# A change to a kernel

A Trainium2 kernel in Tile for eight cores. Each change is traced through the code before it is run; then its result is given, and at the end why.

## The inputs

From the reference program:

~~~python
D_MODEL = 4096
BATCH = 1
SEQ = 256
DEPTH = 1
D_MIX = D_MODEL
D_POOL = D_MIX // 4
D_ATTN = D_MIX // 2
D_SSM = D_MIX - D_POOL - D_ATTN
POOL_WINDOWS = (2, 4, 8, 16)
N_POOL_GROUPS = len(POOL_WINDOWS)
POOL_GROUP = D_POOL // N_POOL_GROUPS
HEAD_DIM = 128
N_HEADS = D_ATTN // HEAD_DIM
Q_BLOCK = 128
SSM_GROUP = 16
N_SSM_GROUPS = D_SSM // SSM_GROUP
SSM_STATE = 64
D_IN = 2 * D_POOL + 4 * D_ATTN + 2 * D_SSM
EPS = 1e-6
kernel_name = "hybrid_pool_stickbreak_s5_parallel"
_SPLIT_SIZES = (D_POOL, D_POOL, D_ATTN, D_ATTN, D_ATTN, D_ATTN, D_SSM, D_SSM)
_SPLIT_OFFSETS = tuple(int(v) for v in np.cumsum(_SPLIT_SIZES)[:-1])
_drawn_inputs = setup_float32
def setup_float32(seed: int = 0) -> dict:
    key = jax.random.key(0)
    ks = jax.random.split(key, 20)
    f32 = jnp.float32
    nrm = lambda k, shape, s: jax.random.normal(k, shape, f32) * s
    n_idx = jnp.arange(SSM_STATE, dtype=f32)
    return {
        "x": jax.random.normal(ks[0], (BATCH, SEQ, D_MODEL), f32),
        "ln_g": 1.0 + nrm(ks[1], (DEPTH, D_MODEL), 0.02),
        "w_in": nrm(ks[2], (DEPTH, D_MODEL, D_IN), D_MODEL ** -0.5),
        "w_pool": nrm(ks[3], (DEPTH, N_POOL_GROUPS, POOL_GROUP, POOL_GROUP), POOL_GROUP ** -0.5),
        "pool_scale": 1.0 + nrm(ks[4], (DEPTH, D_POOL), 0.1),
        "lam_re": -0.5 + nrm(ks[5], (DEPTH, N_SSM_GROUPS, SSM_STATE), 0.01),
        "lam_im": math.pi * n_idx + nrm(ks[6], (DEPTH, N_SSM_GROUPS, SSM_STATE), 0.01),
        "log_dt": jax.random.uniform(ks[7], (DEPTH, N_SSM_GROUPS), f32,
                                     math.log(1e-3), math.log(1e-1)),
        "b_re": nrm(ks[8], (DEPTH, N_SSM_GROUPS, SSM_STATE, SSM_GROUP), (2 * SSM_GROUP) ** -0.5),
        "b_im": nrm(ks[9], (DEPTH, N_SSM_GROUPS, SSM_STATE, SSM_GROUP), (2 * SSM_GROUP) ** -0.5),
        "c_re": nrm(ks[10], (DEPTH, N_SSM_GROUPS, SSM_GROUP, SSM_STATE), (2 * SSM_STATE) ** -0.5),
        "c_im": nrm(ks[11], (DEPTH, N_SSM_GROUPS, SSM_GROUP, SSM_STATE), (2 * SSM_STATE) ** -0.5),
        "d_skip": nrm(ks[12], (DEPTH, D_SSM), 1.0),
        "w_glu": nrm(ks[13], (DEPTH, D_SSM, 2 * D_SSM), D_SSM ** -0.5),
        "b_glu": nrm(ks[14], (DEPTH, 2 * D_SSM), 0.01),
        "branch_g": 1.0 + nrm(ks[15], (DEPTH, D_MIX), 0.02),
        "w_out": nrm(ks[16], (DEPTH, D_MIX, D_MODEL), (2 * DEPTH * D_MIX) ** -0.5),
        "final_g": 1.0 + nrm(ks[17], (D_MODEL,), 0.02),
    }
def setup_float32(seed=0):
    import zlib
    import numpy as np
    out = dict(_drawn_inputs(seed))
    spreads = {}
    factors = {'ln_g': 4.689,
     'pool_scale': 2.977,
     'lam_re': 64.0,
     'lam_im': 41.112,
     'log_dt': 41.944,
     'b_re': 57.328,
     'b_im': 57.784,
     'c_re': 58.176,
     'c_im': 58.624,
     'b_glu': 29.004,
     'branch_g': 20.529,
     'final_g': 8.168}
    for name, (base, spread) in spreads.items():
        noise = np.random.default_rng([zlib.crc32(name.encode()), seed]).standard_normal(out[name].shape)
        drawn = base * np.exp(spread * noise) if base else spread * noise
        out[name] = __import__('jax').numpy.asarray(drawn.astype(out[name].dtype))
    for name, factor in factors.items():
        out[name] = (out[name] * factor).astype(out[name].dtype)
    return out
def setup_inputs():
    return {k: jnp.asarray(v).astype(jnp.bfloat16) for k, v in setup_float32(0).items()}
~~~

## The kernel

This version passes the check below. Parts that the changes do not touch are left out, as marked.

~~~python
import numpy as np
import ml_dtypes
from contextlib import ExitStack
from concourse import bass, mybir, replica_groups
from concourse.libnrt import PhysicalAddress, get_dma_mask_from_physical
N_CORES = 8
EPS = 1e-6
ACT = mybir.ActivationFunctionType
ALU = mybir.AluOpType
AX = mybir.AxisListType
BF = mybir.dt.bfloat16
F32 = mybir.dt.float32
EN = mybir.EngineType
SHARD = ("core_a", "core_b", "hbm")
PAIRED = ("core_b", "hbm", "core_a")
def blk(c):
    return 2 * (c % 4) + c // 4
def input_shard_spec():
    return {
        "w_out": (None, None, SHARD),
        "pool_scale": (None, PAIRED),
        "d_skip": (None, PAIRED),
# ... lines 23 to 32 left out
def _consts():
    i = np.arange(128)
    parity = np.stack([((i // 16) % 2 == 0), ((i // 16) % 2 == 1)], axis=1).astype(np.float32)
    band = np.zeros((4, 256, 256), np.float32)
    for g, w in enumerate((2, 4, 8, 16)):
        for l in range(256):
            lo = max(0, l - w + 1)
            band[g, lo : l + 1, l] = 1.0 / min(l + 1, w)
            band[g, l, l] -= 1.0
    return parity.astype(ml_dtypes.bfloat16), band.astype(ml_dtypes.bfloat16)
class Peers:
    def __init__(self, arm):
        self.arm = arm
        self.rank = arm.logical % N_CORES
        self.base = arm.logical - self.rank
    def phys(self, rank):
        return replica_groups.logical_to_physical_core_id(self.base + rank, self.arm.node_id_4)
    def send(self, cc, rank, out, in_, sem):
        dst = self.phys(rank)
        pa = PhysicalAddress.from_phys(dst, node_id=self.arm.node_id_4)
        cc.remote_dma(out, in_, remote_sem=sem, pid=pa.pnc, routing_id=pa.rid,
                      dma_engine_mask=get_dma_mask_from_physical(self.arm.pa.phys, dst))
    def inc(self, src, dst):
        return bin(get_dma_mask_from_physical(self.phys(src), self.phys(dst))).count("1")
def kernel(tc, ins, outs):
    nc = tc.nc
    V, S, G, T, SP = nc.vector, nc.scalar, nc.gpsimd, nc.tensor, nc.sync
# ... lines 60 to 62 left out
    groups = [list(range(N_CORES))]
    x = ins["x"]
    w_in = ins["w_in"]
    with ExitStack() as es:
        pool = es.enter_context(tc.sbuf_pool(name="sb", bufs=1))
        psA = es.enter_context(tc.psum_pool(name="psA", bufs=3))
        psT = es.enter_context(tc.psum_pool(name="psT", bufs=2))
        psM = es.enter_context(tc.psum_pool(name="psM", bufs=3))
        es.enter_context(tc.manual_schedule(engines={EN.PE, EN.DVE, EN.Activation, EN.Pool}))
        def sb(shape, dt, name):
            return pool.tile(shape, dt, name=name, tag=name)
        def acc(name):
            return psA.tile([128, 512], F32, name=name, tag="acc")
        def misc(name):
            return psM.tile([128, 512], F32, name=name, tag="misc")
        def tps(name):
            return psT.tile([128, 1024], BF, name=name, tag="tp")
        def tpf(name):
            return psT.tile([128, 512], F32, name=name, tag="tp")
        m1 = sb([128, 256], BF, "m1")
        xsl = sb([128, 2, 2, 128], BF, "xsl")
        xsw = sb([128, 2, 2, 128], BF, "xsw")
        pl = sb([128, 256], BF, "pl")
        psw = sb([128, 2, 256], BF, "psw")
        r1 = sb([128, 8, 256], BF, "r1")
        m2 = sb([128, 256 + 6], F32, "m2")
        r2 = sb([128, 8, 256 + 6], F32, "r2")
        m2b = m2[:, 0:256].bitcast(BF)
        r2b = r2[:].bitcast(BF)
        m3 = [sb([128, 256], BF, f"m3{h}") for h in range(2)]
        gsl = sb([128, 2, 256], BF, "gsl")
        gsw = sb([128, 2, 256], BF, "gsw")
        m4 = [sb([128, 258], F32, f"m4{t}") for t in range(2)]
        xn = pool.tile([128, 2, 4096], BF, name="xn", tag="xn")
        xv = x[0].rearrange("(t p) d -> p t d", p=128)
        def load_x(j):
            SP.dma_start(out=xn[:, :, j * 512:(j + 1) * 512], in_=xv[:, :, j * 512:(j + 1) * 512])
        load_x(0)
        apid = S.partition_id()
        lrows = sb([32, 128], BF, "lrows")
        SP.dma_start(out=lrows[:], in_=ins["ln_g"][0].rearrange("(r c) -> r c", c=128))
        pid = SP.partition_id()
        pblk = (pid % 4) * 2 + pid // 4
        identt = sb([128, 128], BF, "identt")
        ident = identt[:]
        G.memset(ident, 0.0)
        G.affine_select(out=ident, in_=ident, pattern=[[-1, 128]], compare_op=ALU.not_equal, fill=1.0, base=0, channel_multiplier=1)
        rows = sb([10, 128], BF, "rows")
        G.dma_start(out=rows[0:4, :], in_=ins["lam_re"][0].rearrange("(j q) p -> j (q p)", q=2))
        G.dma_start(out=rows[4:8, :], in_=ins["lam_im"][0].rearrange("(j q) p -> j (q p)", q=2))
        ldt = sb([4, 2], BF, "ldt")
        G.dma_start(out=ldt[:], in_=ins["log_dt"][0].rearrange("(j q) -> j q", q=2))
        G.dma_start(out=rows[8:9, :], in_=ins["pool_scale"][:, :])
        G.dma_start(out=rows[9:10, :], in_=ins["d_skip"][:, :])
        tim = sb([128, 256], F32, "tim")
        G.iota(tim[:], [[1, 256]], base=0, channel_multiplier=0, allow_small_or_imprecise_dtypes=True)
# ... lines 119 to 125 left out
        G.dma_start(out=parity[:], in_=const_d[:, :])
# ... lines 127 to 131 left out
        eye32 = sb([128, 128], F32, "eye32")
        G.tensor_copy(eye32[:], ident)
        def triangle(out, inside, fill, above):
            G.memset(out, inside)
            sign = 1 if above else -1
            G.affine_select(out=out, in_=out, pattern=[[sign, 128]], compare_op=ALU.is_gt if above else ALU.is_ge,
                            fill=fill, base=0, channel_multiplier=-sign)
# ... lines 139 to 147 left out
        ang = pool.tile([128, 4, 256], F32, name="ang", tag="ang")[:]
        kk = pool.tile([128, 4, 256], F32, name="kk", tag="kk")[:]
        paced = []
        def pace(inst, depth):
            if len(paced) >= depth:
                tc.add_manual_dep(inst.ins, paced[-depth].ins.name,
                                  mybir.DependencyInfo(mybir.DependencyClass.Sync, mybir.DependencyReason.DATA),
                                  reason="short DMA queues beside the exchanges")
            paced.append(inst)
        wt = {}
        wqk = pool.tile([128, 2, 32, 256], BF, name="wqk", tag="wqk")
        def load_w(name, first, width, chunk):
            t = wqk[:, "qk".index(name)] if name in ("q", "k") else (
                pool.tile([128, 32, 256], BF, name="w_" + name, tag="w256", bufs=2))
            wt[name] = t
            def one(c, eng=SP, first=first):
                return eng.dma_start(
                    out=t[:, c * chunk:(c + 1) * chunk, :],
                    in_=w_in[0, c * chunk * 128:(c + 1) * chunk * 128, bass.ds(first, width)]
                    .rearrange("(t p) n -> p t n", p=128),
                )
            return one
        def load_all(name, first, width, ch, depth):
            ld = load_w(name, first, width, ch)
            for j in range(32 // ch):
                pace(ld(j), depth)
# ... lines 174 to 180 left out
        for j in range(8):
            pace(lq(j), 4)
            pace(lk(j), 4)
            if j == 3:
                band = sb([128, 2, 256], BF, "band")
                SP.dma_start(out=band[:], in_=band_d[bass.ds(pid % 4, 1), :, :].rearrange("o (t p) l -> p (o t) l", p=128))
                rowsL = sb([6, 128], BF, "rowsL")
                SP.dma_start(out=rowsL[0:1, :], in_=ins["branch_g"][:, bass.ds(pblk * 128, 128)])
                SP.dma_start(out=rowsL[1:2, :], in_=ins["branch_g"][:, bass.ds(pblk * 128 + 3072, 128)])
                SP.dma_start(out=rowsL[2:4, :], in_=ins["branch_g"][0, bass.ds(pid * 256 + 1024, 256)].rearrange("(r c) -> r c", c=128))
                SP.dma_start(out=rowsL[4:5, :], in_=ins["b_glu"][:, bass.ds(pblk * 128, 128)])
                SP.dma_start(out=rowsL[5:6, :], in_=ins["b_glu"][:, bass.ds(pblk * 128 + 1024, 128)])
        load_all("v", pid * 256 + 6144, 256, 4, 4)
        load_all("g", (pid // 4) * (11264 - 1024) + (pid % 4) * 256 + 1024, 256, 4, 6)
        wpool = sb([128, 2, 128], BF, "wpool")
        SP.dma_start(out=wpool[:], in_=ins["w_pool"][0, 0].rearrange("(t p) d -> p t d", p=128))
        wglu = sb([128, 8, 2, 128], BF, "wglu")
        for i in range(2):
            pace(SP.dma_start(out=wglu[:, :, i, :], in_=ins["w_glu"][0, :, bass.ds(pblk * 128 + 1024 * i, 128)].rearrange("(t p) n -> p t n", p=128)), 4)
        load_all("ag", pid * 256 + 8192, 256, 4, 4)
        fg = sb([128, 512], BF, "fg")
        SP.dma_start(out=fg[:], in_=ins["final_g"][:].partition_broadcast(128))
        wo = pool.tile([128, 32, 512], BF, name="wo", tag="wqk")
        wov = ins["w_out"][0].rearrange("(t p) n -> p t n", p=128)
        for first, step in ((0, 1), (4, 1), (24, 1), (28, 1), (8, 2), (16, 2), (9, 2), (17, 2)):
            for a in (first, first + 2 * step):
                kts = slice(a, a + step + 1, step)
                pace(SP.dma_start(out=wo[:, kts, :], in_=wov[:, kts, :]), 4)
        junkA = sb([128, 512], BF, "junkA")
        junkV = sb([128, 512], BF, "junkV")
        warmt = sb([128, 256], BF, "warmt")
        warm = warmt[:]
        V.memset(warm, 0.0)
        epsh = sb([128, 8], F32, "epsh")
        V.memset(epsh[:], -0.5)
        epsn = sb([128, 16], F32, "epsn")
        V.memset(epsn[:], EPS / 16)
        onesf = sb([128, 128], F32, "onesf")
        V.memset(onesf[:], 1.0)
        halfpi = sb([128, 1], F32, "halfpi")
        V.memset(halfpi[:], float(np.float32(np.pi / 2)))
        tload = sb([128, 1], F32, "tload")
        S.activation(tload[:], halfpi[:], ACT.Exp)
        ones1 = sb([128, 1], BF, "ones1")
        V.memset(ones1[:], 1.0)
        dpid = V.partition_id()
        wps = misc("warm")
        def warmup(n):
            for _ in range(n):
                T.matmul(wps[:, 0:256], warm[:, 0:128], warm, start=True, stop=True, skip_group_check=True)
        warmup(12)
        xT = sb([128, 32, 256], BF, "xT")
        ssx = sb([128, 2, 8], F32, "ssx")
        lng = sb([128, 32], F32, "lng")
        accX = acc("accX")
        def transposes(j):
            halves = [tps(f"xt{j}"), misc(f"xs{j}")[:].bitcast(BF)]
            if j == 0:
                lps = misc("lps")[:, 0:32].bitcast(BF)
                T.transpose(lps[:, 0:32], lrows[:, :], ident[0:32, 0:32])
                V.tensor_copy(lng[:], lps[:, 0:32])
            for i in range(4):
                for t in range(2):
                    T.transpose(halves[i // 2][:, (i % 2 * 2 + t) * 128:(i % 2 * 2 + t + 1) * 128],
                                xn[:, t, (j * 4 + i) * 128:(j * 4 + i + 1) * 128], ident)
            for i in range(2):
                kt = j * 4 + i
                V.tensor_scalar(xT[:, kt, :], halves[0][:, i * 256:(i + 1) * 256], lng[:, kt:kt + 1], None, ALU.mult)
                S.activation(xT[:, kt + 2, :], halves[1][:, i * 256:(i + 1) * 256], ACT.Copy, scale=lng[:, kt + 2:kt + 3])
        def squares(j):
            S.activation(junkA[:], xn[:, 0, j * 512:(j + 1) * 512], ACT.Square, accum_out=ssx[:, 0, j:j + 1])
            V.scalar_tensor_tensor(junkV[:], xn[:, 1, j * 512:(j + 1) * 512], 1.0, xn[:, 1, j * 512:(j + 1) * 512],
                                   ALU.mult, ALU.mult, accum_out=ssx[:, 1, j:j + 1])
        def pu(j):
            for i in range(4):
                kt = j * 4 + i
                for t in range(2):
                    T.matmul(accX[:, t * 256:(t + 1) * 256], xT[:, kt, t * 128:(t + 1) * 128], wt["pu"][:, kt, :],
                             start=(kt == 0 and t == 0), stop=(kt == 31), skip_group_check=True)
# ... lines 260 to 265 left out
        def s4(n):
            return sb([128, 4], F32, "s4" + n)[:]
        hx, th, f, k1, em, er, den, cr, ci, s1, c1, sn, cs, t1, t2 = (
            s4(n) for n in ("hx", "th", "f", "k1", "em", "er", "den", "cr", "ci", "s1", "c1", "sn", "cs", "t1", "t2"))
        MAGIC = 12582912.0
        TWO_PI = 2 * np.pi
        C1 = 6.28125
        C2 = float(np.float32(TWO_PI - C1))
        PI_S = 3.1415925
# ... lines 275 to 277 left out
        def s5_inputs(i):
            for q in range(2):
                V.tensor_copy(bnat[i][q * 64:(q + 1) * 64, :, q, :], bld[i][q * 64:(q + 1) * 64, :, :])
                V.tensor_scalar(cnat[i][:, q, :], cld[i][:], parity[:, q:q + 1], None, ALU.mult)
        def s5_columns(vps):
# ... lines 283 to 293 left out
            V.tensor_scalar(k1, k1, MAGIC, None, ALU.subtract)
            V.reciprocal(t2, t1)
            V.scalar_tensor_tensor(t1, k1, -C1, f, ALU.mult, ALU.add)
            V.scalar_tensor_tensor(em, th, 2.0, t2, ALU.mult, ALU.mult)
            V.scalar_tensor_tensor(t1, k1, -C2, t1, ALU.mult, ALU.add)
            V.tensor_scalar(er, em, 1.0, None, ALU.add)
            V.tensor_scalar(f, t1, 1.0 / TWO_PI, None, ALU.mult)
            S.activation(s1, f, ACT.Sin, scale=PI_S)
            S.activation(sn, f, ACT.Sin, scale=2 * PI_S)
        def s5_coef():
            V.scalar_tensor_tensor(c1, s1, -2.0, s1, ALU.mult, ALU.mult)
            V.tensor_tensor(t2, er, sn, ALU.mult)
            V.scalar_tensor_tensor(t1, c1, 1.0, em, ALU.add, ALU.mult)
            V.tensor_tensor(ci, t2, lr, ALU.mult)
            V.tensor_tensor(t1, t1, c1, ALU.add)
            V.tensor_tensor(cs, t2, li, ALU.mult)
            V.tensor_tensor(cr, t1, lr, ALU.mult)
            V.tensor_tensor(t2, t1, li, ALU.mult)
            V.tensor_tensor(cr, cr, cs, ALU.add)
            V.tensor_tensor(ci, ci, t2, ALU.subtract)
            V.tensor_tensor(cr, cr, den, ALU.mult)
            V.tensor_tensor(ci, ci, den, ALU.mult)
        xres = sb([128, 2, 512], BF, "xres")
        transposes(0)
        squares(0)
        warmup(3)
        pu(0)
        transposes(1)
        squares(1)
        for j in range(1, 8):
            if j < 7:
                transposes(j + 1)
                squares(j + 1)
            if j == 4:
                V.tensor_copy(rowsB[:].rearrange("j (q p) -> j q p", q=2), ldt[:, :, None].to_broadcast([4, 2, 64]))
            if j >= 6:
                s5_inputs(j - 6)
            pu(j)
        r3 = pool.tile([128, 8, 2, 256], BF, name="r3", tag="r3")
        exchanges = ExitStack()
        cc = exchanges.enter_context(tc.collective(replica_groups=groups, sems=7,
                                                   shared_outs=[r1[:], r2[:], r3[:], gsw[:], psw[:], xsw[:]]))
        e1, e2, e3a, e3b, eg, ep, ex = cc.sems
        accQ = acc("accQ")
        accK = acc("accK")
        def qk(lo, hi):
            for kt in range(lo, hi):
                for a, nm in ((accQ, "q"), (accK, "k")):
                    for h in range(2):
                        T.matmul(a[:, h * 256:(h + 1) * 256], wt[nm][:, kt, h * 128:(h + 1) * 128], xT[:, kt, :],
                                 start=(kt == 0 and h == 0), stop=(kt == 31), skip_group_check=True)
        ss2 = sb([128, 2], F32, "ss2")
        V.tensor_reduce(ss2[:], ssx[:], AX.X, ALU.add)
        rs = sb([128, 2], F32, "rs")
        ms2 = sb([128, 2], F32, "ms2")
        V.tensor_scalar(ms2[:], ss2[:], 1.0 / 4096, EPS, ALU.mult, ALU.add)
        G.tensor_tensor(rs[:], ms2[:], epsh[:, 0:2], ALU.pow)
        def halves_of(a, t):
            return a[:, t * 256:(t + 1) * 256].rearrange("p (h c) -> p h c", h=2)
        V.tensor_scalar(xsl[:, :, 0, :], halves_of(accX, 0), rs[:, 0:1], None, ALU.mult)
        S.activation(xsl[:, :, 1, :], halves_of(accX, 1), ACT.Copy, scale=rs[:, 1:2])
        for arm in tc.SwitchCoreId([EN.Pool]):
            me = Peers(arm)
            r, branch = me.rank, me.rank // 4
            for h in range(2):
                me.send(cc, r % 4 + 4 * h, xsw[:, branch], xsl[:, h], ex)
            cc.wait_inc(ex, me.inc(r % 4, r) + me.inc(r % 4 + 4, r), acquire=[xsw[:]])
        V.tensor_copy(xres[:], xn[:, :, bass.ds(dpid * 512, 512)])
        vps = misc("vps")[:, 0:32].bitcast(BF)
        T.transpose(vps[:, 0:10], rows[:, :], ident[0:10, 0:10])
        T.transpose(vps[:, 10:14], rowsB[:, :], ident[0:4, 0:4])
        s5_columns(vps)
        qk(0, 8)
        BT = sb([128, 2, 128], BF, "BT")
        CT = sb([128, 2, 128], F32, "CT")
# ... lines 369 to 374 left out
        for i in range(4):
            V.tensor_scalar(ang[:, i, :], tim[:], f[:, i:i + 1], None, ALU.mult)
        V.tensor_scalar(kk, ang, MAGIC, MAGIC, ALU.add, ALU.subtract)
        V.tensor_tensor(ang, ang, kk, ALU.subtract)
        qk(8, 10)
        uT = sb([128, 256], BF, "uT")
# ... lines 381 to 389 left out
        for arm in tc.SwitchCoreId([EN.Pool]):
            me = Peers(arm)
            r = me.rank
            for peer in (r % 4, r % 4 + 4):
                me.send(cc, peer, psw[:, r // 4, :], pl[:], ep)
            cc.wait_inc(ep, me.inc(r % 4, r) + me.inc(r % 4 + 4, r), acquire=[psw[:]])
        rsw = sb([128, 2, 128], F32, "rsw")
        for t in range(2):
# ... lines 398 to 411 left out
        ssm = pool.tile([128, 16, 2, 256], BF, name="ssm", tag="xn")
        states = {}
        def bu(j):
            bp = tpf(f"bu{j}")
            for i in range(2):
                T.matmul(bp[:, i * 256:(i + 1) * 256], BT[32 * j:32 * j + 32, i, :], uT[32 * j:32 * j + 32, :],
                         start=(i == 0), stop=True, skip_group_check=True)
            S.activation(ssm[:, j].rearrange("p i t -> p (i t)"), bp[:], ACT.Copy)
# ... lines 420 to 435 left out
        def yj(j):
            for i in range(2):
                T.matmul(yps[32 * j:32 * j + 32, 0:256], Cc[i][:, 32 * j:32 * j + 32], states[j][:, i, :],
                         start=(i == 0), stop=(i == 1), skip_group_check=True)
# ... lines 440 to 467 left out
        def vproj(lo, hi):
            for kt in range(lo, hi):
                for t in range(2):
                    T.matmul(accV[:, t * 256:(t + 1) * 256], xT[:, kt, t * 128:(t + 1) * 128], wt["v"][:, kt, :],
                             start=(kt == 0 and t == 0), stop=(kt == 31), skip_group_check=True)
# ... lines 473 to 487 left out
        for t in range(2):
            S.activation(v[:, t, :], accV[:, t * 256:(t + 1) * 256], ACT.Copy, scale=rs[:, t:t + 1])
        def proj_cm(a, name, h, lo, hi, first):
            for kt in range(lo, hi):
                T.matmul(a[:, h * 256:(h + 1) * 256], wt[name][:, kt, h * 128:(h + 1) * 128], xT[:, kt, :],
                         start=(kt == 0 and first), stop=(kt == 31), skip_group_check=True)
        with exchanges:
# ... lines 495 to 511 left out
            n = cc.remote_dma_broadcast_einops(r1[:], m1[:], remote_sem=e1, repeat="R p f -> S p R f")
            cc.wait_inc(e1, n, acquire=[r1[:]])
            proj_cm(accG, "g", 0, 14, 32, True)
            vpl = misc("vpl")[:, 0:8].bitcast(BF)
            T.transpose(vpl[:, 0:6], rowsL[:, :], ident[0:6, 0:6])
            vecL = sb([128, 6], F32, "vecL")
# ... lines 518 to 521 left out
            hbg = sb([128, 1], F32, "hbg")
            V.tensor_scalar(hbg[:], bg, 0.5, None, ALU.mult)
            yaps = tpf("yaps")
            for h in range(2):
                T.matmul(yaps[:, h * 256:(h + 1) * 256], v[:, 0, h * 128:(h + 1) * 128], wts[h][:, 0:256],
                         start=(h == 0), stop=False, skip_group_check=True)
                T.matmul(yaps[:, h * 256 + 128:(h + 1) * 256], v[:, 1, h * 128:(h + 1) * 128], wts[h][:, 256:384],
                         start=False, stop=True, skip_group_check=True)
            proj_cm(accG, "g", 1, 0, 32, False)
            yagl = pool.tile([128, 2, 2, 256], F32, name="yagl", tag="ang")
            yat, gl = yagl[:, 0], yagl[:, 1]
            V.tensor_copy(yat.rearrange("p h q -> p (h q)"), yaps[:])
            sqa = sb([128, 2, 256], BF, "sqa")
            S.activation(sqa[:], yat, ACT.Square)
            r4w = pool.tile([128, 2, 8, 258], F32, name="r4w", tag="w256", bufs=2)
            G.memset(r4w[:], 0.0)
            V.tensor_tensor(gl, accG[:].rearrange("p (h t) -> p h t", h=2), rsb[:, None, :].to_broadcast([128, 2, 256]), ALU.mult)
            S.activation(gsl[:], gl, ACT.Silu)
            for arm in tc.SwitchCoreId([EN.Pool]):
                me = Peers(arm)
                r, branch = me.rank, me.rank // 4
                for h in range(2):
                    me.send(cc, r % 4 + 4 * h, gsw[:, branch, :], gsl[:, h, :], eg)
                cc.wait_inc(eg, me.inc(r % 4, r) + me.inc(r % 4 + 4, r), acquire=[gsw[:]])
            mps = misc("mps")
            for i in range(2):
                T.matmul(mps[:, 0:256], wpool[:, i, :], psw[:, i, :], start=(i == 0), stop=(i == 1))
            ypl = sb([128, 256], F32, "ypl")
            V.tensor_scalar(ypl[:], mps[:, 0:256], pscale, None, ALU.mult)
            sqp = sb([128, 256], BF, "sqp")
            S.activation(sqp[:], ypl[:], ACT.Square)
            gps = misc("gps")
            for i in (1, 0):
                for r in range(8):
                    T.matmul(gps[:, i * 256:(i + 1) * 256], wglu[:, blk(r), i, :], r1[:, r, :],
                             start=(r == 0 and i == 1), stop=(r == 7), skip_group_check=True)
            sgt = sb([128, 256], F32, "sgt")
            S.activation(sgt[:], gps[:, 256:512], ACT.Tanh, scale=0.5, bias=hbg[:])
            V.tensor_scalar(sgt[:], sgt[:], 0.5, 0.5, ALU.mult, ALU.add)
            yss = sb([128, 256], F32, "yss")
            V.scalar_tensor_tensor(yss[:], gps[:, 0:256], bv, sgt[:], ALU.add, ALU.mult)
            sqs = sb([128, 256], BF, "sqs")
            S.activation(sqs[:], yss[:], ACT.Square)
            V.scalar_tensor_tensor(m2b[:, 0:256], ypl[:], g_pool, gsw[:, 0, :], ALU.mult, ALU.mult)
            V.scalar_tensor_tensor(m2b[:, 256:512], yss[:], g_ssm, gsw[:, 1, :], ALU.mult, ALU.mult)
            accA = [acc(f"accA{h}") for h in range(2)]
            def agate(h, lo, hi):
                for kt in range(lo, hi):
                    T.matmul(accA[h][:, 0:256], wt["ag"][:, kt, h * 128:(h + 1) * 128], xT[:, kt, :], start=(kt == 0), stop=(kt == 31))
            def agate_out(h):
                gla = pool.tile([128, 256], F32, name=f"gla{h}", tag="gla", bufs=2)
                V.tensor_tensor(gla[:], accA[h][:, 0:256], rsb[:], ALU.mult)
                sla = pool.tile([128, 256], F32, name=f"sla{h}", tag="sla", bufs=2)
                S.activation(sla[:], gla[:], ACT.Silu)
                V.scalar_tensor_tensor(m3[h][:], yat[:, h, :], g_attn[h], sla[:], ALU.mult, ALU.mult)
                return cc.remote_dma_broadcast_einops(r3[:, :, h, :], m3[h][:], remote_sem=(e3a, e3b)[h], repeat="R p f -> S p R f")
            agate(0, 0, 16)
            ssp = misc("ssp")
            for t in range(2):
                tsl = slice(t * 128, (t + 1) * 128)
                T.matmul(ssp[:, t * 3:t * 3 + 1], sqp[:, tsl], ones1[:], start=(t == 0), stop=True, skip_group_check=True)
                T.matmul(ssp[:, t * 3 + 1:t * 3 + 2], sqs[:, tsl], ones1[:], start=False, stop=True, skip_group_check=True)
                for h in range(2):
                    T.matmul(ssp[:, t * 3 + 2:t * 3 + 3], sqa[:, h, tsl], ones1[:], start=False, stop=(h == 1), skip_group_check=True)
            V.tensor_copy(m2[:, 256:262], ssp[:, 0:6])
            n2 = cc.remote_dma_broadcast_einops(r2[:], m2[:], remote_sem=e2, repeat="R p f -> S p R f")
            agate(0, 16, 32)
            n3a = agate_out(0)
            cc.wait_inc(e2, n2, acquire=[r2[:]])
            sst = sb([128, 6], F32, "sst")
            V.tensor_reduce(sst[:], r2[:, :, 256:262].rearrange("p r c -> p c r"), AX.X, ALU.add)
            scl = sb([128, 2, 3], F32, "scl")
            sstv = sst[:].rearrange("p (t b) -> p t b", t=2)
            V.tensor_scalar(scl[:, :, 0:2], sstv[:, :, 0:2], 1.0 / 1024, EPS, ALU.mult, ALU.add)
            V.tensor_scalar(scl[:, :, 2:3], sstv[:, :, 2:3], 1.0 / 2048, EPS, ALU.mult, ALU.add)
            bsc = sb([128, 6], F32, "bsc")
            agate(1, 0, 32)
            G.tensor_tensor(bsc[:], scl[:].rearrange("p t b -> p (t b)"), epsh[:, 0:6], ALU.pow)
            n3b = agate_out(1)
            cc.wait_inc(e3a, n3a, acquire=[r3[:, :, 0, :]])
            cc.wait_inc(e3b, n3b, acquire=[r3[:, :, 1, :]])
        r4 = [r4w[:, t] for t in range(2)]
        r4b = [r.bitcast(BF) for r in r4]
        fin2 = pool.tile([128, 2, 8, 512], BF, name="fin2", tag="xn")
        ot = pool.tile([128, 2, 512], F32, name="o", tag="kk")
        o = [ot[:, t, :] for t in range(2)]
        ALL = slice(0, 512)
        with tc.collective(replica_groups=groups, sems=2, shared_outs=[r4w[:]]) as ce:
            def proj(bank, src, cols):
                for i, (l, kt) in enumerate(src):
                    T.matmul(bank[:, cols], l, wo[:, kt, cols], start=(i == 0), stop=(i == len(src) - 1), skip_group_check=True)
            def attn(t):
                return [(r3[:, r, h, t * 128:(t + 1) * 128], 8 + 2 * r + h) for h in range(2) for r in range(8)]
            def pooled(t):
                return [(r2b[:, r, t * 128:(t + 1) * 128], blk(r)) for r in range(8)]
            def ssmed(t):
                return [(r2b[:, r, 256 + t * 128:256 + (t + 1) * 128], 24 + blk(r)) for r in range(8)]
            def add(t, bank, b, prev, cols):
                V.scalar_tensor_tensor(o[t][:, cols], bank[:, cols], bsc[:, t * 3 + b:t * 3 + b + 1], prev[:, cols], ALU.mult, ALU.add)
            V.memset(m4[0][:, 256:257], 0.0)
            S.activation(tload[:], halfpi[:], ACT.Sqrt)
            ssq = sb([128, 2], F32, "ssq")
            def send(t, cols, ss, sent=0):
                S.activation(junkA[:, cols], o[t][:, cols], ACT.Square, accum_out=ss)
                words = slice(cols.start // 2, cols.stop // 2)
                V.tensor_tensor(m4[t][:, words].bitcast(BF), o[t][:, cols], fg[:, cols], ALU.mult)
                if sent:
                    words = slice(words.start, 258)
                for arm in tc.SwitchCoreId([EN.Pool]):
                    me = Peers(arm)
                    me.send(ce, 0, r4w[:, t, me.rank, words], m4[t][:, words], ce.sems[t])
                    if sent and me.rank == 0:
                        ce.wait_inc(ce.sems[t], sum(me.inc(r, 0) for r in range(N_CORES)) * sent, acquire=[r4[t]])
            rst = [sb([128, 1], F32, f"rst{t}") for t in range(2)]
            def final_scale(t):
                fs = sb([128, 1], F32, f"fs{t}")
                fsj = sb([128, 8, 2], F32, f"fsj{t}")
                V.scalar_tensor_tensor(fsj[:], r4[t][:, :, 256:258], 1.0 / 4096,
                                       epsn[:].rearrange("p (r h) -> p r h", h=2), ALU.mult, ALU.add, accum_out=fs[:])
                S.activation(rst[t][:], fs[:], ACT.Sqrt)
                V.reciprocal(rst[t][:], rst[t][:])
            def store(t, first, last):
                fin, src = fin2[:, t, first:last], r4b[t][:, first:last, 0:512]
                V.tensor_scalar(fin, src, rst[t][:], None, ALU.mult)
                SP.dma_start(out=outs[0][0, t * 128:(t + 1) * 128, first * 512:last * 512], in_=fin.rearrange("p r c -> p (r c)"))
            op = [acc("op0"), acc("op1")]
            os0 = acc("os0")
            def pool_part(t):
                proj(op[t], pooled(t), ALL)
                add(t, op[t], 0, xres[:, t, :], ALL)
            def ssm_part(t):
                proj(os0, ssmed(t), ALL)
                add(t, os0, 1, o[t], ALL)
            pool_part(0)
            ssm_part(0)
            oa0 = misc("oa0")
            proj(oa0, attn(0), ALL)
            add(0, oa0, 2, o[0], ALL)
            send(0, ALL, m4[0][:, 257:258], 1)
            pool_part(1)
            C = [slice(0, 256), slice(256, 384), slice(384, 512)]
            os1 = [misc("os1a"), misc("os1b"), misc("os1c")]
            oa1 = [tpf("oa1a"), tpf("oa1b"), acc("oa1c")]
            for i in range(3):
                proj(os1[i], ssmed(1), C[i])
                add(1, os1[i], 1, o[1], C[i])
                proj(oa1[i], attn(1), C[i])
                add(1, oa1[i], 2, o[1], C[i])
                send(1, C[i], ssq[:, i:i + 1] if i < 2 else m4[1][:, 257:258], 3 * (i == 2))
                if i == 0:
                    final_scale(0)
                if i == 1:
                    store(0, 0, 2)
                    V.tensor_tensor(m4[1][:, 256:257], ssq[:, 0:1], ssq[:, 1:2], ALU.add)
            store(0, 2, 4)
            store(0, 4, 6)
            store(0, 6, 8)
            final_scale(1)
            store(1, 0, 1)
            store(1, 1, 2)
            store(1, 2, 4)
            store(1, 4, 6)
            store(1, 6, 8)
~~~

## The check

Each version is built for the chip and then run in the instruction-level simulator with its race detector on. The run must end, and the outputs must be finite and agree with the reference within bounds. A version can fail by a data race, a semaphore race, a deadlock, NaN or inf, wrong values, a read of memory that it has not written, or a refusal by the build. The simulator fills memory that was never written with NaN and refuses most reads of bytes that still belong to an earlier tile. Tile gives a tile its slot at its first write; tiles of one tag take their slots in the order in which the code first writes them, while other ready work may be reordered; a deadlock over slots is found when the kernel is built.

## Change 1, to the kernel above

~~~diff
--- before.py
+++ after.py
@@ -85,14 +85,14 @@
         pl = sb([128, 256], BF, "pl")
         psw = sb([128, 2, 256], BF, "psw")
         r1 = sb([128, 8, 256], BF, "r1")
-        m2 = sb([128, 256 + 6], F32, "m2")
-        r2 = sb([128, 8, 256 + 6], F32, "r2")
+        m2 = sb([128, 256 + 9], F32, "m2")
+        r2 = sb([128, 8, 256 + 9], F32, "r2")
         m2b = m2[:, 0:256].bitcast(BF)
         r2b = r2[:].bitcast(BF)
         m3 = [sb([128, 256], BF, f"m3{h}") for h in range(2)]
         gsl = sb([128, 2, 256], BF, "gsl")
         gsw = sb([128, 2, 256], BF, "gsw")
-        m4 = [sb([128, 258], F32, f"m4{t}") for t in range(2)]
+        m4 = [sb([128, 258 if g == 0 else 130], F32, f"m4{g}") for g in range(3)]
         xn = pool.tile([128, 2, 4096], BF, name="xn", tag="xn")
         xv = x[0].rearrange("(t p) d -> p t d", p=128)
         def load_x(j):
@@ -200,6 +200,12 @@
         load_all("ag", pid * 256 + 8192, 256, 4, 4)
         fg = sb([128, 512], BF, "fg")
         SP.dma_start(out=fg[:], in_=ins["final_g"][:].partition_broadcast(128))
+        fgw = sb([128, 256], BF, "fgw")
+        xrw = sb([128, 2, 256], BF, "xrw")
+        for h in range(2):
+            SP.dma_start(out=fgw[h * 64:(h + 1) * 64, :], in_=ins["final_g"][h * 256:(h + 1) * 256].partition_broadcast(64))
+            SP.dma_start(out=xrw[h * 64:(h + 1) * 64, :, :],
+                         in_=x[0, 128:256, bass.ds(pid * 512 + h * 256, 256)].rearrange("(g t) c -> t g c", g=2))
         wo = pool.tile([128, 32, 512], BF, name="wo", tag="wqk")
         wov = ins["w_out"][0].rearrange("(t p) n -> p t n", p=128)
         for first, step in ((0, 1), (4, 1), (24, 1), (28, 1), (8, 2), (16, 2), (9, 2), (17, 2)):
@@ -211,10 +217,11 @@
         warmt = sb([128, 256], BF, "warmt")
         warm = warmt[:]
         V.memset(warm, 0.0)
-        epsh = sb([128, 8], F32, "epsh")
+        epsh = sb([128, 9], F32, "epsh")
         V.memset(epsh[:], -0.5)
-        epsn = sb([128, 16], F32, "epsn")
-        V.memset(epsn[:], EPS / 16)
+        epsn = sb([128, 2, 16], F32, "epsn")
+        V.memset(epsn[:, 0, :], EPS / 16)
+        V.memset(epsn[:, 1, :], EPS / 32)
         onesf = sb([128, 128], F32, "onesf")
         V.memset(onesf[:], 1.0)
         halfpi = sb([128, 1], F32, "halfpi")
@@ -313,10 +320,10 @@
             V.tensor_tensor(ci, ci, t2, ALU.subtract)
             V.tensor_tensor(cr, cr, den, ALU.mult)
             V.tensor_tensor(ci, ci, den, ALU.mult)
-        xres = sb([128, 2, 512], BF, "xres")
+        xres = sb([128, 512], BF, "xres")
         transposes(0)
         squares(0)
-        warmup(3)
+        warmup(1)
         pu(0)
         transposes(1)
         squares(1)
@@ -358,7 +365,7 @@
             for h in range(2):
                 me.send(cc, r % 4 + 4 * h, xsw[:, branch], xsl[:, h], ex)
             cc.wait_inc(ex, me.inc(r % 4, r) + me.inc(r % 4 + 4, r), acquire=[xsw[:]])
-        V.tensor_copy(xres[:], xn[:, :, bass.ds(dpid * 512, 512)])
+        V.tensor_copy(xres[:], xn[:, 0, bass.ds(dpid * 512, 512)])
         vps = misc("vps")[:, 0:32].bitcast(BF)
         T.transpose(vps[:, 0:10], rows[:, :], ident[0:10, 0:10])
         T.transpose(vps[:, 10:14], rowsB[:, :], ident[0:4, 0:4])
@@ -533,8 +540,10 @@
             V.tensor_copy(yat.rearrange("p h q -> p (h q)"), yaps[:])
             sqa = sb([128, 2, 256], BF, "sqa")
             S.activation(sqa[:], yat, ACT.Square)
-            r4w = pool.tile([128, 2, 8, 258], F32, name="r4w", tag="w256", bufs=2)
-            G.memset(r4w[:], 0.0)
+            r4a = pool.tile([128, 8, 258], F32, name="r4a", tag="w256", bufs=2)
+            r4g = [sb([128, 8, 130], F32, f"r4g{g}") for g in range(2)]
+            for r in [r4a] + r4g:
+                G.memset(r[:], 0.0)
             V.tensor_tensor(gl, accG[:].rearrange("p (h t) -> p h t", h=2), rsb[:, None, :].to_broadcast([128, 2, 256]), ALU.mult)
             S.activation(gsl[:], gl, ACT.Silu)
             for arm in tc.SwitchCoreId([EN.Pool]):
@@ -577,108 +586,133 @@
                 return cc.remote_dma_broadcast_einops(r3[:, :, h, :], m3[h][:], remote_sem=(e3a, e3b)[h], repeat="R p f -> S p R f")
             agate(0, 0, 16)
             ssp = misc("ssp")
-            for t in range(2):
-                tsl = slice(t * 128, (t + 1) * 128)
-                T.matmul(ssp[:, t * 3:t * 3 + 1], sqp[:, tsl], ones1[:], start=(t == 0), stop=True, skip_group_check=True)
-                T.matmul(ssp[:, t * 3 + 1:t * 3 + 2], sqs[:, tsl], ones1[:], start=False, stop=True, skip_group_check=True)
+            def sums(rows, col, tok, first):
+                for b, parts in enumerate(([sqp[:, tok]], [sqs[:, tok]], [sqa[:, 0, tok], sqa[:, 1, tok]])):
+                    for i, part in enumerate(parts):
+                        T.matmul(ssp[rows, col + b:col + b + 1], part, ones1[:], start=(first and b == 0), stop=(i == len(parts) - 1),
+                                 skip_group_check=True)
+            sums(slice(0, 128), 0, slice(0, 128), True)
+            for g in range(2):
                 for h in range(2):
-                    T.matmul(ssp[:, t * 3 + 2:t * 3 + 3], sqa[:, h, tsl], ones1[:], start=False, stop=(h == 1), skip_group_check=True)
-            V.tensor_copy(m2[:, 256:262], ssp[:, 0:6])
+                    sums(slice(h * 64, h * 64 + 64), 3 + 3 * g, slice(128 + 64 * g, 192 + 64 * g), False)
+            V.tensor_copy(m2[:, 256:265], ssp[:, 0:9])
             n2 = cc.remote_dma_broadcast_einops(r2[:], m2[:], remote_sem=e2, repeat="R p f -> S p R f")
             agate(0, 16, 32)
             n3a = agate_out(0)
             cc.wait_inc(e2, n2, acquire=[r2[:]])
-            sst = sb([128, 6], F32, "sst")
-            V.tensor_reduce(sst[:], r2[:, :, 256:262].rearrange("p r c -> p c r"), AX.X, ALU.add)
-            scl = sb([128, 2, 3], F32, "scl")
-            sstv = sst[:].rearrange("p (t b) -> p t b", t=2)
+            sst = sb([128, 9], F32, "sst")
+            V.tensor_reduce(sst[:], r2[:, :, 256:265].rearrange("p r c -> p c r"), AX.X, ALU.add)
+            scl = sb([128, 3, 3], F32, "scl")
+            sstv = sst[:].rearrange("p (t b) -> p t b", t=3)
             V.tensor_scalar(scl[:, :, 0:2], sstv[:, :, 0:2], 1.0 / 1024, EPS, ALU.mult, ALU.add)
             V.tensor_scalar(scl[:, :, 2:3], sstv[:, :, 2:3], 1.0 / 2048, EPS, ALU.mult, ALU.add)
-            bsc = sb([128, 6], F32, "bsc")
+            bsc = sb([128, 9], F32, "bsc")
             agate(1, 0, 32)
-            G.tensor_tensor(bsc[:], scl[:].rearrange("p t b -> p (t b)"), epsh[:, 0:6], ALU.pow)
+            G.tensor_tensor(bsc[:], scl[:].rearrange("p t b -> p (t b)"), epsh[:, 0:9], ALU.pow)
             n3b = agate_out(1)
             cc.wait_inc(e3a, n3a, acquire=[r3[:, :, 0, :]])
             cc.wait_inc(e3b, n3b, acquire=[r3[:, :, 1, :]])
-        r4 = [r4w[:, t] for t in range(2)]
-        r4b = [r.bitcast(BF) for r in r4]
-        fin2 = pool.tile([128, 2, 8, 512], BF, name="fin2", tag="xn")
-        ot = pool.tile([128, 2, 512], F32, name="o", tag="kk")
-        o = [ot[:, t, :] for t in range(2)]
-        ALL = slice(0, 512)
-        with tc.collective(replica_groups=groups, sems=2, shared_outs=[r4w[:]]) as ce:
-            def proj(bank, src, cols):
+        r4 = [r4a, r4g[0], r4g[1]]
+        r4b = [r[:].bitcast(BF) for r in r4]
+        width = [512, 256, 256]
+        token = [slice(0, 128), slice(128, 192), slice(192, 256)]
+        fin2 = pool.tile([128, 8, 1024], BF, name="fin2", tag="xn")
+        fins = [fin2[:, :, 0:512], fin2[:, :, 512:768], fin2[:, :, 768:1024]]
+        ot = pool.tile([128, 1024], F32, name="o", tag="kk")
+        o = [ot[:, 0:512], ot[:, 512:768], ot[:, 768:1024]]
+        resid = [xres[:], xrw[:, 0, :], xrw[:, 1, :]]
+        gain = [fg[:], fgw[:], fgw[:]]
+        pair = sb([128, 2, 64], F32, "pair")
+        V.memset(m4[0][:, 256:257], 0.0)
+        V.memset(m4[1][:, 128:129], 0.0)
+        for h in range(2):
+            V.tensor_tensor(pair[:, h, :], eye32[:, 0:64], eye32[:, 64:128], ALU.add)
+        S.activation(tload[:], halfpi[:], ACT.Sqrt)
+        with tc.collective(replica_groups=groups, sems=3, shared_outs=[r[:] for r in r4]) as ce:
+            def proj(bank, g, src, cols):
                 for i, (l, kt) in enumerate(src):
-                    T.matmul(bank[:, cols], l, wo[:, kt, cols], start=(i == 0), stop=(i == len(src) - 1), skip_group_check=True)
-            def attn(t):
-                return [(r3[:, r, h, t * 128:(t + 1) * 128], 8 + 2 * r + h) for h in range(2) for r in range(8)]
-            def pooled(t):
-                return [(r2b[:, r, t * 128:(t + 1) * 128], blk(r)) for r in range(8)]
-            def ssmed(t):
-                return [(r2b[:, r, 256 + t * 128:256 + (t + 1) * 128], 24 + blk(r)) for r in range(8)]
-            def add(t, bank, b, prev, cols):
-                V.scalar_tensor_tensor(o[t][:, cols], bank[:, cols], bsc[:, t * 3 + b:t * 3 + b + 1], prev[:, cols], ALU.mult, ALU.add)
-            V.memset(m4[0][:, 256:257], 0.0)
-            S.activation(tload[:], halfpi[:], ACT.Sqrt)
-            ssq = sb([128, 2], F32, "ssq")
-            def send(t, cols, ss, sent=0):
-                S.activation(junkA[:, cols], o[t][:, cols], ACT.Square, accum_out=ss)
+                    flags = dict(start=(i == 0), stop=(i == len(src) - 1), skip_group_check=True)
+                    if g == 0:
+                        T.matmul(bank[:, cols], l, wo[:, kt, cols], **flags)
+                    else:
+                        for h in range(2):
+                            T.matmul(bank[h * 64:(h + 1) * 64, cols], l, wo[:, kt, h * 256 + cols.start:h * 256 + cols.stop], **flags)
+            def attn(g):
+                return [(r3[:, r, h, token[g]], 8 + 2 * r + h) for h in range(2) for r in range(8)]
+            def pooled(g):
+                return [(r2b[:, r, token[g]], blk(r)) for r in range(8)]
+            def ssmed(g):
+                return [(r2b[:, r, 256 + token[g].start:256 + token[g].stop], 24 + blk(r)) for r in range(8)]
+            def part(g, b, bank, cols=None):
+                cols = cols or slice(0, width[g])
+                proj(bank, g, (pooled, ssmed, attn)[b](g), cols)
+                prev = resid[g] if b == 0 else o[g]
+                V.scalar_tensor_tensor(o[g][:, cols], bank[:, cols], bsc[:, g * 3 + b:g * 3 + b + 1], prev[:, cols], ALU.mult, ALU.add)
+            def send(g, cols, waits):
+                last = cols.stop == width[g]
+                ss = width[g] // 2 + last
+                S.activation(junkA[:, cols], o[g][:, cols], ACT.Square, accum_out=m4[g][:, ss:ss + 1])
                 words = slice(cols.start // 2, cols.stop // 2)
-                V.tensor_tensor(m4[t][:, words].bitcast(BF), o[t][:, cols], fg[:, cols], ALU.mult)
-                if sent:
-                    words = slice(words.start, 258)
+                V.tensor_tensor(m4[g][:, words].bitcast(BF), o[g][:, cols], gain[g][:, cols], ALU.mult)
+                if last:
+                    words = slice(words.start, words.stop + 2)
                 for arm in tc.SwitchCoreId([EN.Pool]):
                     me = Peers(arm)
-                    me.send(ce, 0, r4w[:, t, me.rank, words], m4[t][:, words], ce.sems[t])
-                    if sent and me.rank == 0:
-                        ce.wait_inc(ce.sems[t], sum(me.inc(r, 0) for r in range(N_CORES)) * sent, acquire=[r4[t]])
-            rst = [sb([128, 1], F32, f"rst{t}") for t in range(2)]
-            def final_scale(t):
-                fs = sb([128, 1], F32, f"fs{t}")
-                fsj = sb([128, 8, 2], F32, f"fsj{t}")
-                V.scalar_tensor_tensor(fsj[:], r4[t][:, :, 256:258], 1.0 / 4096,
-                                       epsn[:].rearrange("p (r h) -> p r h", h=2), ALU.mult, ALU.add, accum_out=fs[:])
-                S.activation(rst[t][:], fs[:], ACT.Sqrt)
-                V.reciprocal(rst[t][:], rst[t][:])
-            def store(t, first, last):
-                fin, src = fin2[:, t, first:last], r4b[t][:, first:last, 0:512]
-                V.tensor_scalar(fin, src, rst[t][:], None, ALU.mult)
-                SP.dma_start(out=outs[0][0, t * 128:(t + 1) * 128, first * 512:last * 512], in_=fin.rearrange("p r c -> p (r c)"))
-            op = [acc("op0"), acc("op1")]
-            os0 = acc("os0")
-            def pool_part(t):
-                proj(op[t], pooled(t), ALL)
-                add(t, op[t], 0, xres[:, t, :], ALL)
-            def ssm_part(t):
-                proj(os0, ssmed(t), ALL)
-                add(t, os0, 1, o[t], ALL)
-            pool_part(0)
-            ssm_part(0)
-            oa0 = misc("oa0")
-            proj(oa0, attn(0), ALL)
-            add(0, oa0, 2, o[0], ALL)
-            send(0, ALL, m4[0][:, 257:258], 1)
-            pool_part(1)
-            C = [slice(0, 256), slice(256, 384), slice(384, 512)]
-            os1 = [misc("os1a"), misc("os1b"), misc("os1c")]
-            oa1 = [tpf("oa1a"), tpf("oa1b"), acc("oa1c")]
-            for i in range(3):
-                proj(os1[i], ssmed(1), C[i])
-                add(1, os1[i], 1, o[1], C[i])
-                proj(oa1[i], attn(1), C[i])
-                add(1, oa1[i], 2, o[1], C[i])
-                send(1, C[i], ssq[:, i:i + 1] if i < 2 else m4[1][:, 257:258], 3 * (i == 2))
-                if i == 0:
-                    final_scale(0)
-                if i == 1:
-                    store(0, 0, 2)
-                    V.tensor_tensor(m4[1][:, 256:257], ssq[:, 0:1], ssq[:, 1:2], ALU.add)
+                    me.send(ce, 0, r4[g][:, me.rank, words], m4[g][:, words], ce.sems[g])
+                    if me.rank == 0:
+                        for w, n in waits:
+                            ce.wait_inc(ce.sems[w], sum(me.inc(r, 0) for r in range(N_CORES)) * n, acquire=[r4[w][:]])
+            rst = [sb([128, 1], F32, f"rst{g}") for g in range(3)]
+            def mean_square(g):
+                fs = sb([128, 1], F32, f"fs{g}")
+                fsj = sb([128, 8, 2], F32, f"fsj{g}")
+                V.scalar_tensor_tensor(fsj[:], r4[g][:, :, width[g] // 2:width[g] // 2 + 2], 1.0 / 4096,
+                                       epsn[:, min(g, 1), :].rearrange("p (r h) -> p r h", h=2), ALU.mult, ALU.add, accum_out=fs[:])
+                if g == 0:
+                    S.activation(rst[g][:], fs[:], ACT.Sqrt)
+                else:
+                    both = misc(f"both{g}")
+                    T.matmul(both[:, 0:1], pair[:].rearrange("p h t -> p (h t)"), fs[:], start=True, stop=True, skip_group_check=True)
+                    S.activation(rst[g][:], both[:, 0:1], ACT.Sqrt)
+            def inverse(g):
+                V.reciprocal(rst[g][:], rst[g][:])
+            def store(g, first, last):
+                fin, src = fins[g][:, first:last, :], r4b[g][:, first:last, 0:width[g]]
+                V.tensor_scalar(fin, src, rst[g][:], None, ALU.mult)
+                dst = outs[0][0, token[g], first * 512:last * 512]
+                if g == 0:
+                    SP.dma_start(out=dst.rearrange("t (r c) -> t r c", c=512), in_=fin)
+                else:
+                    dst = dst.rearrange("t (r h c) -> h t r c", h=2, c=256)
+                    for h, eng in enumerate((SP, S)):
+                        eng.dma_start(out=dst[h], in_=fin[h * 64:(h + 1) * 64])
+            part(0, 0, acc("op0"))
+            part(0, 1, acc("os0"))
+            part(0, 2, misc("oa0"))
+            send(0, slice(0, 512), [(0, 1)])
+            part(1, 0, acc("op1"))
+            part(1, 1, misc("os1"))
+            part(1, 2, misc("oa1"))
+            send(1, slice(0, 256), [])
+            part(2, 0, tpf("op2"))
+            C = [slice(0, 128), slice(128, 256)]
+            part(2, 1, tpf("os2a"), C[0])
+            mean_square(0)
+            inverse(0)
+            part(2, 2, acc("oa2a"), C[0])
+            send(2, C[0], [(1, 1)])
+            store(0, 0, 2)
+            part(2, 1, acc("os2b"), C[1])
+            part(2, 2, acc("oa2b"), C[1])
+            send(2, C[1], [(2, 2)])
             store(0, 2, 4)
             store(0, 4, 6)
             store(0, 6, 8)
-            final_scale(1)
-            store(1, 0, 1)
-            store(1, 1, 2)
-            store(1, 2, 4)
-            store(1, 4, 6)
-            store(1, 6, 8)
+            mean_square(1)
+            inverse(1)
+            store(1, 0, 4)
+            store(1, 4, 8)
+            mean_square(2)
+            inverse(2)
+            store(2, 0, 4)
+            store(2, 4, 8)
~~~

### Trace

1. The hunks, in order.
- `m2` goes to 265 fp32 and `r2` to `[128, 8, 265]`. `m4` becomes three tiles of 258, 130 and 130 words.
- New `fgw` and `xrw`, loaded by four SP DMAs.
- `epsh` has 9 columns; `epsn` becomes `[128, 2, 16]`, holding EPS/16 and EPS/32.
- `xres` shrinks to `[128, 512]`, `warmup(3)` becomes `warmup(1)`, and the `xres` copy takes token tile 0 only.
- `r4w` is replaced by `r4a` (tag `w256`) and two `r4g` tiles with own tags, all memset by Pool.
- The `ssp` sums go from 6 to 9 columns, with 64-row pieces; `sst`, `scl` and `bsc` become 9 wide.
- The tail has three token groups (128, 64, 64). Groups 1 and 2 put columns 0-255 on partitions 0-63 and columns 256-511 on 64-127. There are three semaphores, a new `pair` matmul, and stores on SP and Activation.

2. `m2`/`r2`. Payload is words 0:256; statistics are 256:265. `r2b` is `[128, 8, 530]` in bf16, and the reads use 0:256 (pool) and 256:512 (ssm). `ssmed(2)` reads 256+192 to 256+256 = 512, so it stays clear of the statistics. The broadcast has equal `f` = 265 on both sides. Closed.

3. Do the `ssp` sums keep their accumulation bits? The first matmul is `ssp[0:128, 0:1]` with start=True, which clears the bits of the bank in all four quadrants. After that, `first and b == 0` is false everywhere.
- Columns 1 and 2 find clear bits and overwrite; the second `sqa` part then adds.
- For g=0, h=0, rows 0:64 of columns 3, 4, 5 are overwritten; for h=1, rows 64:128 of the same columns. These are different quadrants, so the per-quadrant setting of bits does not mix them.
- For g=1, columns 6, 7, 8 use tokens 192:256.

The Trainium skill's PSUM page says `first_mm` clears bank × quadrants and that a later write onto a clear bit overwrites, which fits. All of `ssp[:, 0:9]` is written before `V.tensor_copy(m2[:, 256:265], ssp[:, 0:9])`.

4. Scales. `sst` viewed as `(t b)` with t=3 gives columns 3g+b. `scl` branches 0 and 1 divide by 1024, branch 2 by 2048. `bsc` reads `epsh[:, 0:9]`, and the memset covers all 9. Partition h*64+t of column 3+3g+b holds the sum for token 128+64g+t in both halves. This matches `bsc[:, g * 3 + b:...]` in `part`.

5. Do the residual and gain match that layout? `xrw[h*64+t, g, c]` is x at token 128+64g+t, column pid*512+h*256+c. `resid[1]` and `resid[2]` take g=0 and g=1. `fgw` at partition half h has `final_g[h*256:(h+1)*256]`; the passing line puts the whole `final_g` into 512 columns, so the local length is 512. Both tiles are written under these names before their reads, and the DMA-to-DVE dependency is tracked. The `xres` copy still precedes `ssm` in the `xn` slot. Closed.

6. `proj` for groups 1 and 2. lhsT is `[128, 64]`; output is partitions 0:64, then 64:128; the moving operand is `wo[:, kt, h*256+cols]`. At i=0 both halves start: h=1's start comes after h=0's first product. Does it clear h=0's bits? The zero region is the quadrants written, so h=1 clears quadrants 2 and 3 only, and h=0's i=1 product still adds. Middle trips alternate halves; at i=15 of `attn` both stop. Partition starts 0 and 64 are legal column tiles. `bank[:, cols]` is then fully written for DVE.

7. PSUM slots.
- `acc` (3): ..., accG, accA0, accA1, op0, os0, op1, oa2a, os2b, oa2b. Each new tile follows the third one back, already consumed by DVE: oa2a follows op0, os2b follows os0, oa2b follows op1.
- `misc` (3): oa0, os1, oa1, both1, both2. both1 needs oa0, consumed long before.
- `tp` (2): op2 and os2a come after `yaps`, and nothing follows.

No tile waits on a later reader, so no cycle appears here. Eight banks in total, as before.

8. `send`.
- Group 0: ss = 256+1 = 257, word 256 memset, words 0:258 sent.
- Group 1: ss = 129, word 128 memset, words 0:130.
- Group 2, C[0]: last is false, ss = 128, words 0:64. C[1]: ss = 129, words 64:128 extended to 130. Word 128 was written by the first call, and it leaves with the second send.

The second call's writes are disjoint in bytes from the first DMA's source. All 130 words of group 2 are covered exactly once.

9. Semaphores. Rank 0's Pool order: send 0, wait sems[0]×1; send 1; send 2a, wait sems[1]×1; send 2b, wait sems[2]×2. Each sem gets one, one and two sends per rank. sems[2] is waited once, for the full total, so a wait met by only some of the sends cannot occur. Other ranks' arms hold no `wait_inc` here, so none of them holds up the sends that rank 0 counts. Could DVE read `r4` early? `mean_square(0)` follows send 0 with acquire of `r4[0]`, `mean_square(1)` follows send 2a, and `mean_square(2)` follows send 2b. On other ranks it reads the memset zeros, hence finite.

10. `r4` memory. `G.memset` covers all three tiles. `r4a` takes the `w256` slot after `g`'s last read by `proj_cm`, as `r4w` did. Remote writes come inside `with tc.collective(...)`, which names all three as shared. `r4b[g][..., 0:width]` reads 512 or 256 bf16, which are the payload.

11. Mean square. Group 0: 16 × EPS/16 = EPS. Groups 1 and 2: each partition sums 8 ranks over its own column half plus EPS/2. `pair[p, h, t]` is 1 where p mod 64 = t, so the product adds partitions t and t+64 and gives the total plus EPS on both halves. Inputs are fp32 SBUF; output is PSUM column 0, read by the ACT Sqrt. TensorE writes PSUM and ScalarE reads it, both legal. `eye32` is written by `G.tensor_copy(eye32[:], ident)`; no printed line overwrites it, though some lines are left out.

12. Stores. `fins` slices are 512, 256 and 256 columns of `fin2` (8×1024×2 = 16384 bytes, `xn`'s size). For g≥1, `(r h c)` with h=2, c=256 gives dst[h] `[64, 4, 256]`, equal to `fin[h*64:(h+1)*64]`. Columns are r*512+h*256+c, matching the layout. The Activation DMA of `store(1, ...)` waits on DVE, and `mean_square(2)`'s Sqrt follows it. No cycle.

13. Space. `r4g` adds 8320 bytes, `pair` 512, `fgw` 512; `xrw` balances `xres`; the `w256` slots shrink by 256 in all. Net is near 9 KiB. Printed tiles come to roughly 175 KB of about 208 KiB; left-out tiles (`bnat`, `wts` and others) prevent a full total. Open, but nothing printed shows an overflow.

14. Weighing. `h`, `g` and `r` are rebound at kernel level, but the closures take them as parameters or bind them in their own loops, so no stale name arises. `warmup(1)` only changes dummy work. The riskiest new access is the interleaved two-half `proj`, closed by the per-quadrant zero region of `bank[h * 64:(h + 1) * 64, cols]`. Next is SBUF space. No printed line leads to a failure, so the forecast is a pass.

Verdict before the run: it passes the check (chance of passing: 82 in 100).

### Result

The version passed the check.

## Why change 1 passed

A near version read memory that it had not written, or went out of bounds:

~~~text
concourse.bass_interp.WorkerFailure: Worker process crashed during simulation: 1 (exit code 1), 2 (exit code 1), 3 (exit code 1), 5 (exit code 1), 6 (exit code 1), 7 (exit code 1)
Worker 1 raised RuntimeError: Attempt to read data for sbuf tensor m2_114 (id: 12) accessed memory that's partially uninitialized
(The other workers' errors are in this exception's `raised`, and on stderr.)
~~~

From that version to this one:

~~~diff
--- before.py
+++ after.py
@@ -86,6 +86,6 @@
         psw = sb([128, 2, 256], BF, "psw")
         r1 = sb([128, 8, 256], BF, "r1")
-        m2 = sb([128, 256 + 10], F32, "m2")
-        r2 = sb([128, 8, 256 + 10], F32, "r2")
+        m2 = sb([128, 256 + 9], F32, "m2")
+        r2 = sb([128, 8, 256 + 9], F32, "r2")
         m2b = m2[:, 0:256].bitcast(BF)
         r2b = r2[:].bitcast(BF)
~~~

The place where the version could most easily have broken is the statistics broadcast. `cc.remote_dma_broadcast_einops(r2[:], m2[:], ...)` sends the whole of `m2`, so every word of `m2` needs a local writer. That rule comes from the code and the checker: the simulator refuses most reads of memory never written, this broadcast's among them.

Three writes fill the tile. `m2b[:, 0:256]` and `m2b[:, 256:512]` are 512 bf16 elements, which are words 0 to 255. `V.tensor_copy(m2[:, 256:265], ssp[:, 0:9])` fills words 256 to 264. With `256 + 9` the tile has 265 words, and all of them are written.

The near version declared `256 + 10`, and its only difference is the width of `m2` and `r2`. Word 265 then exists but no printed line writes it, and the broadcast reads it. The message names `m2_114` as "partially uninitialized", which fits that single column. `r2` has the same width as `m2` in both versions, so no mismatch of shapes was involved. The copy's source is covered too: `sums` fills `ssp` columns 0 to 2 over all rows, and 3 to 8 in two 64-row halves.

The split output banks hold because `bank[h * 64:(h + 1) * 64, cols]` keeps the halves in different quadrants, and the Trainium skill's PSUM page confines a clear to the quadrants written.

On a chip. No chip run of this version is shown, and a pass in the simulator leaves that open.

The trace in hindsight. The forecast was right. Steps 2 and 3 decided it together: step 2 set the payload at words 0:256 and the statistics at 256:265, and step 3 quoted the copy that fills those nine words. Step 2 gave the broadcast's `f` as 265, but neither step drew from it that every word of `m2` needs a local writer.

Step 9 is false in "Rank 0's Pool order: send 0, wait sems[0]×1": `wait_inc` there holds no engine; later accesses to the acquired `r4` tile wait. Its counts of one, one and two sends per rank are right.

Step 13 left space open because some tiles are not printed; the pass settles that the build finds room. Step 10's slot order and step 11's `eye32` also leaned on left-out lines, and the pass shows no fault there.

To carry over. When columns are added to a tile that one DMA sends whole, compare its declared width with the sum of the slices written locally; one spare column is an uninitialised read.
